# A change to a kernel

A Trainium2 kernel in raw Bass. Each change is traced through the code before it is run; then its result is given, and at the end why.

## The inputs

From the reference program:

~~~python
D_MODEL = 1024
BATCH = 1
SEQ = 512
DEPTH = 1
GLA_HEADS = 4
GLA_DK = D_MODEL // 8
GLA_DV = D_MODEL // 4
GLA_GATE_RANK = 16
GLA_TAU = 16.0
GLA_CHUNK = 64
GLA_K_WIDTH = GLA_HEADS * GLA_DK
GLA_V_WIDTH = GLA_HEADS * GLA_DV
ATT_GROUPS = ((128, 1), (512, 4), (2048, 16))
ATT_HEADS_PER_GROUP = 8
ATT_HEAD_DIM = 64
ATT_BLOCK = 128
ROT_DIM = ATT_HEAD_DIM // 4
ROPE_THETA = 500000.0
ATT_QKV_WIDTH = len(ATT_GROUPS) * ATT_HEADS_PER_GROUP * ATT_HEAD_DIM
ATT_OUT_WIDTH = ATT_HEADS_PER_GROUP * ATT_HEAD_DIM
IN_SPLIT_SIZES = (GLA_K_WIDTH, GLA_K_WIDTH, GLA_V_WIDTH, GLA_V_WIDTH, GLA_GATE_RANK,
                  ATT_QKV_WIDTH, ATT_QKV_WIDTH, ATT_QKV_WIDTH, D_MODEL, D_MODEL)
IN_WIDTH = sum(IN_SPLIT_SIZES)
N_EXPERTS = 32
TOP_K = 4
EXPERT_FF = D_MODEL
SWIGLU_LIMIT = 7.0
SWIGLU_ALPHA = 1.702
MOE_BLOCK = 128
EPS = 1e-5
kernel_name = 'hybrid_gla_dilated_attn_moe'
_drawn_inputs = setup_inputs
def setup_inputs(seed: int = 0) -> dict:
    key = jax.random.key(seed)
    ks = jax.random.split(key, 17)
    def nrm(k, shape, scale):
        return jax.random.normal(k, shape, jnp.float32) * scale
    return {
        'x': nrm(ks[0], (BATCH, SEQ, D_MODEL), 1.0),
        'norm_mix_g': 1.0 + nrm(ks[1], (DEPTH, D_MODEL), 0.02),
        'w_in': nrm(ks[2], (DEPTH, D_MODEL, IN_WIDTH), D_MODEL ** -0.5),
        'gla_gate_up': nrm(ks[3], (DEPTH, GLA_GATE_RANK, GLA_K_WIDTH), GLA_GATE_RANK ** -0.5),
        'gla_gate_bias': nrm(ks[4], (DEPTH, GLA_K_WIDTH), 0.1),
        'gla_norm_g': 1.0 + nrm(ks[5], (DEPTH, GLA_DV), 0.02),
        'w_branch_gla': nrm(ks[6], (DEPTH, GLA_V_WIDTH, D_MODEL), GLA_V_WIDTH ** -0.5),
        'w_branch_att': nrm(ks[7], (DEPTH, ATT_OUT_WIDTH, D_MODEL), ATT_OUT_WIDTH ** -0.5),
        'w_mix_out': nrm(ks[8], (DEPTH, D_MODEL, D_MODEL), D_MODEL ** -0.5),
        'norm_ffn_g': 1.0 + nrm(ks[9], (DEPTH, D_MODEL), 0.02),
        'router_w': nrm(ks[10], (DEPTH, D_MODEL, N_EXPERTS), D_MODEL ** -0.5),
        'router_b': nrm(ks[11], (DEPTH, N_EXPERTS), 0.01),
        'expert_w_gate_up': nrm(ks[12], (DEPTH, N_EXPERTS, D_MODEL, 2 * EXPERT_FF), D_MODEL ** -0.5),
        'expert_b_gate_up': nrm(ks[13], (DEPTH, N_EXPERTS, 2 * EXPERT_FF), 0.01),
        'expert_w_down': nrm(ks[14], (DEPTH, N_EXPERTS, EXPERT_FF, D_MODEL), EXPERT_FF ** -0.5),
        'expert_b_down': nrm(ks[15], (DEPTH, N_EXPERTS, D_MODEL), 0.01),
        'norm_final_g': 1.0 + nrm(ks[16], (D_MODEL,), 0.02),
    }
def setup_inputs(seed=0):
    import zlib
    import numpy as np
    out = dict(_drawn_inputs(seed))
    spreads = {}
    factors = {'expert_b_gate_up': 8.0, 'expert_b_down': 8.0, 'norm_final_g': 2.859}
    for name, (base, spread) in spreads.items():
        noise = np.random.default_rng([zlib.crc32(name.encode()), seed]).standard_normal(out[name].shape)
        drawn = base * np.exp(spread * noise) if base else spread * noise
        out[name] = jnp.asarray(drawn.astype(out[name].dtype))
    for name, factor in factors.items():
        out[name] = (out[name] * factor).astype(out[name].dtype)
    return out
~~~

## The kernel

This version passes the check below. Parts that the changes do not touch are left out, as marked.

~~~python
import math
from contextlib import ExitStack, contextmanager
import numpy as np
import concourse.bass as bass
from concourse import mybir
F32 = mybir.dt.float32
F32R = mybir.dt.float32r
I32 = mybir.dt.int32
U32 = mybir.dt.uint32
ALU = mybir.AluOpType
ACT = mybir.ActivationFunctionType
AX = mybir.AxisListType
P = 128
SEQ, D_MODEL = 512, 1024
NB = SEQ // P
KT = D_MODEL // P
HALF_KT = KT // 2
COLS = 512
# ... lines 19 to 28 left out
QUARTER = P // RES
# ... lines 30 to 41 left out
def shape_constants():
# ... lines 43 to 64 left out
    keep = np.ones((P, GLA_HEADS * SEQ), np.float32)
# ... lines 66 to 72 left out
    e = np.zeros((P, N_EXPERTS), np.float32)
# ... lines 74 to 86 left out
        self.before = self.at + self.n
# ... lines 88 to 91 left out
class Kernel:
    def __init__(self, nc, t):
        self.nc, self.t, self.groups = nc, t, 0
    def sem(self, name):
        handle = self.nc.alloc_semaphore(name=name)
        if self.stage_sems is not None:
            self.stage_sems.append(handle)
        return handle
# ... lines 100 to 109 left out
    def build(self):
        nc = self.nc
        with ExitStack() as top:
# ... lines 113 to 115 left out
            self.chain_sem = {e: self.sem(f"chain_{e}") for e in ("pe", "act", "dve", "pool", "sp")}
            self.chain = {}
            self.loaded = [self.sem(f"chunk_loaded{c}") for c in range(2)]
            self.hi_done = [self.sem(f"chunk_hi_done{c}") for c in range(2)]
            self.lo_done = [self.sem(f"chunk_lo_done{c}") for c in range(2)]
            self.chunk_used = self.sem("chunk0_used")
            self.bank_full = [self.sem(f"bank_full{b}") for b in range(NB)]
            self.bank_free = [self.sem(f"bank_free{b}") for b in range(NB)]
# ... lines 124 to 133 left out
            self.yg_stored, self.yg_back = self.sem("y_gla_stored"), self.sem("y_gla_back")
# ... lines 135 to 138 left out
            with ExitStack() as late:
# ... lines 140 to 142 left out
                with ExitStack() as further:
                    self.further_memory(further)
                with ExitStack() as moe:
                    self.bias_split = self.sb(moe, "bias_hi_lo", [P, 2, COLS], F32R)
                    self.bias_rows = [self.sb(moe, f"bias_rows{u}", [P, COLS]) for u in range(2)]
                    self.bias_in = [self.sem(f"bias_rows_in{u}") for u in range(2)]
                    self.expert_hi = [self.sb(moe, f"expert_hi{j}", [P, 2, self.WIDE], F32R) for j in range(self.SLOTS)]
                    self.expert_lo = [self.sb(moe, f"expert_lo{j}", [P, 2, self.WIDE], F32R) for j in range(self.SLOTS)]
                    self.rowsT = [self.sb(moe, n, [P, KT, P], F32R) for n in ("rowsT_hi", "rowsT_lo")]
                    self.actT = [self.sb(moe, n, [P, KT, P], F32R) for n in ("activationsT_hi", "activationsT_lo")]
                    self.chunk_loaded = [self.sem(f"expert_chunk_loaded{j}") for j in range(self.RING)]
                    self.expert_ring = [self.sb(moe, f"expert_chunk{j}", [P, 2, self.WIDE]) for j in range(self.RING)]
                    self.weight_rows = self.sb(moe, "weights_hi_hi_lo", [P, NB, 3, N_EXPERTS], F32R)
                    self.slot_no = self.sb(moe, "slot_numbers_from_1", [P, P])
                    self.hot = self.sb(moe, "slots_one_hot", [P, NB, P], F32R)
                    self.extra, self.run, self.past, self.ones_e = (
                        self.sb(moe, n, [P, N_EXPERTS]) for n in ("extra_blocks", "extra_sums", "past", "ones_e"))
                    self.far = self.sb(moe, "beyond_first_block", [P, NB, N_EXPERTS])
                    self.none = self.sb(moe, "empty_slot", [P, 1])
                    self.record = self.sb(moe, "choice_token_and_weight", [P, NB, TOP_K, 2])
                    self.address = self.sb(moe, "choice_row_of_table", [P, NB, TOP_K], I32)
                    self.lists = self.sb(moe, "lists_of_experts", [P, N_EXPERTS, 2])
                    self.ones = self.sb(moe, "ones_r", [P, P], F32R)
                    self.index = [self.sb(moe, f"row_index{u}", [P, 1], I32) for u in range(self.UNROLL)]
                    self.weight = [self.sb(moe, f"row_weight{u}", [P, 1]) for u in range(self.UNROLL)]
                    self.moe = {n: self.sem("moe_" + n) for n in (
                        "tables_in", "weight_rows", "weights_turned", "hi", "lo", "slots_free", "gu", "sig", "p", "act",
                        "act_turned", "aT_hi", "aT_lo", "y_out", "scattered", "hot", "listed", "none", "index", "gathered",
                        "x_turned", "x_hi", "x_lo", "cleared", "passed", "weights_out", "hot_turned", "hotT", "y_hi",
                        "y_lo", "totals", "table_cleared", "records", "placed", "lists_in", "half_set", "summed", "squared", "means", "powed", "done")}
                    self.residual_stored, self.normed_stored = self.sem("residual_stored"), self.sem("normed_stored")
                    self.out_stored = self.sem("out_stored")
                    self.total_sb = [self.expert_ring[b // 2][:, b % 2, :] for b in range(NB)]
                    with self.stage() as s:
# ... lines 177 to 182 stand in the diff
        return c
    def mixer(self, stack):
        self.low = self.sb(stack, "att_window0_low_then_y_att_split", [P, KT, SEQ], F32R)
        self.x_hi = self.sb(stack, "xT_hi", [P, KT, SEQ], F32R)
        self.x_lo = self.sb(stack, "xT_lo", [P, KT, SEQ], F32R)
        self.ring(stack)
        with ExitStack() as s:
            self.gla(s)
        self.back = self.sb(stack, "att_qT_then_y_glaT", [P, KT, SEQ])
        self.ya = self.h[:, 0:NB // 2, :].rearrange("p b n -> p (b n)").rearrange("p (k n) -> p k n", n=SEQ)
        with ExitStack() as s:
            self.attention(s)
        self.yg = self.back
        self.gate = self.sb(stack, "gatesT", [P, 2 * KT, SEQ])
        self.yg_split = [self.sb(stack, "y_glaT_" + n, [P, KT, SEQ], F32R) for n in ("hi", "lo")]
        self.ya_split = [self.low[:, at:at + HALF_KT, :] for at in (0, HALF_KT)]
        self.gated = self.sb(stack, "gated_gla", [P, 2, SEQ])
    def ring(self, stack):
        self.raw = [self.sb(stack, f"chunk{c}", [P, HALF_KT, COLS]) for c in range(2)]
        self.whi = [self.sb(stack, f"chunk_hi{c}", [P, HALF_KT, COLS], F32R) for c in range(2)]
        self.wlo = [self.sb(stack, f"chunk_lo{c}", [P, HALF_KT, COLS], F32R) for c in range(2)]
    def load_group(self, sp, g, source):
        for c in range(2):
            sp.wait_ge(self.lo_done[c], g)
            sp.dma_start(self.raw[c][:], source(c)).then_inc(self.loaded[c], 16)
    def split_hi(self, act, g, c):
        act.wait_ge(self.loaded[c], g * 16 + 16)
        act.wait_ge(self.bank_full[NB - 1] if c else self.chunk_used, g)
        act.copy(self.whi[c][:], self.raw[c][:]).then_inc(self.hi_done[c], 1)
    def split_lo(self, dve, g, c):
        dve.wait_ge(self.hi_done[c], g + 1)
        dve.tensor_tensor(self.wlo[c][:], self.raw[c][:], self.whi[c][:].bitcast(F32),
                          ALU.subtract).then_inc(self.lo_done[c], 1)
    def multiply_group(self, pe, g, tokens, weights_stay=False, lhs=None, between=None, ready=None):
# ... lines 217 to 230 left out
    def multiply_block(self, pe, c, b, bank, tokens, weights_stay=False, lhs=None):
        x_hi, x_lo = lhs or (self.x_hi, self.x_lo)
        for kk in range(HALF_KT):
            k = HALF_KT * c + kk
            hi, lo = self.whi[c], self.wlo[c]
            if weights_stay:
                col = slice(b * P, (b + 1) * P)
                passes = ((hi[:, kk, col], x_hi[:, k, :]), (hi[:, kk, col], x_lo[:, k, :]), (lo[:, kk, col], x_hi[:, k, :]))
            else:
                tok = tokens(b)
                passes = ((x_hi[:, k, tok], hi[:, kk, :]), (x_hi[:, k, tok], lo[:, kk, :]), (x_lo[:, k, tok], hi[:, kk, :]))
            for n, (stationary, moving) in enumerate(passes):
                last = pe.matmul(bank, stationary, moving, start=(k == 0 and n == 0), stop=(k == KT - 1 and n == 2))
# ... lines 244 to 249 left out
    @staticmethod
    def block_of(b):
        return slice(b * P, (b + 1) * P)
    @staticmethod
# ... lines 254 to 295 left out
            self.gla_stage(s, qk, v, sg, b_sum, mask, kd, decay)
    def gla_stage(self, stack, qk, v, sg, b_sum, mask, kdT, decay):
        nc, t = self.nc, self.t
        H, L = GLA_HEADS, SEQ
        GROUPS_QK, GROUPS_V, GROUPS_R = 2 * GLA_K_WIDTH // COLS, GLA_V_WIDTH // COLS, GLA_V_WIDTH // COLS
        base = self.groups
        base_r, base_v = base + GROUPS_QK, base + GROUPS_QK + GROUPS_R
        self.groups = base_att = base_v + GROUPS_V
        C, STEPS, LAST_UPDATE = GLA_CHUNK, 2 * NB, N_CHUNKS - 1
        z = kdT
        keep = self.sb(stack, "scan_keep_sb", [P, H * L])
        w_lr = self.sb(stack, "w_lr", [P, KT, P])
        w_lr_split = self.sb(stack, "w_lr_hi_hi_hi_lo", [P, KT, 4, QUARTER], F32R)
        w_rank = w_lr[:, :, 0:GLA_RANK]
        lrT = self.sb(stack, "lrT_hi_lo_hi_rest", [P, L], F32R)
        up = self.sb(stack, "gate_up_four_times", [P, GLA_K_WIDTH])
        up_split = self.sb(stack, "gate_up_hi_hi_lo_hi", [P, GLA_K_WIDTH], F32R)
        part_rows = lambda n: slice(n * QUARTER, (n + 1) * QUARTER)
        bias = self.sb(stack, "gate_bias_col", [P, H])
        g_row = self.sb(stack, "gla_norm_g_row", [P, GLA_DV])
        ss = self.sb(stack, "x_sum_squares", [P, NB])
        rs = self.sb(stack, "x_rstd", [P, NB])
        minus_half = self.sb(stack, "minus_half0", [P, 1])
        x = v
        x_sq = b_sum[:].rearrange("p h n -> p (h n)").rearrange("p (b n) -> p b n", n=D_MODEL)
        g = z[:, 0:2, :].rearrange("p h n -> p (h n)")
        soft = self.yg[:, 0:H, :]
        grow, shrink = self.yg[:, 0:H, :], self.yg[:, H:2 * H, :]
        by_chunk = lambda ap: ap.rearrange("p (c n) -> p c n", n=GLA_CHUNK)
        x_in = [self.sem(f"x_in{b}") for b in range(NB)]
        ident_in, g_in, squared, mean_done, powed = (self.sem(n) for n in (
            "identity_in", "norm_mix_g_in", "x_squared", "x_mean_done", "x_powed"))
        scaled, turned, xh_done, xl_done = (self.sem(n) for n in ("x_scaled", "x_turned", "xh_done", "xl_done"))
# ... lines 329 to 334 stand in the diff
        at = self.sb(stack, "products_masked", [P, 3, 2, P])
        spare = b_sum[:].rearrange("p h n -> p (h n)")
        y = spare[:, 0:4 * GLA_DV].rearrange("p (u j n) -> p u j n", u=2, j=2)
        kd = spare[:, 4 * GLA_DV:6 * GLA_DV].rearrange("p (u j n) -> p u j n", u=2, j=2)
        sq = spare[:, 6 * GLA_DV:].rearrange("p (j n) -> p j n", j=2)
        state_slots = (keep[:, 0:D_MODEL], keep[:, D_MODEL:], w_lr[:].rearrange("p k n -> p (k n)"))
        state = [ap.rearrange("p (h n) -> p h n", n=GLA_DV) for ap in state_slots]
        y_ss = self.sb(stack, "gla_sum_squares", [P, STEPS, 2])
        y_rs = self.sb(stack, "gla_rstd", [P, STEPS, 2])
        S = {n: self.sem("gla_" + n) for n in (
            "cleared", "kd_turned", "kd_out", "products", "masked", "updates", "state_done", "o_full", "y_squared",
            "y_means", "y_powed", "y_done", "y_turned", "y_out")}
        qe, ke = qk[:, 0], qk[:, 1]
        kd_bank, product_bank = self.bank[0], self.bank[1]
        u_of = lambda c, j: self.bank[2 + c % 2][:, j * GLA_DV:(j + 1) * GLA_DV]
        o_of = lambda d, j: self.bank[4 + d % 2][:, j * GLA_DV:(j + 1) * GLA_DV]
        y_bank = lambda d: self.bank[6 + d % 2]
        mask_bits = mask[:].rearrange("p j n -> p (j n)").bitcast(I32)
        place = lambda d: divmod(d, 2)
        cols = lambda j: slice(j * P, (j + 1) * P)
        values = lambda h: slice(h * GLA_DV, (h + 1) * GLA_DV)
        chunks = lambda n: [c for c in (2 * n, 2 * n + 1) if c < LAST_UPDATE]
        states_until = lambda d: 4 * min(d, STEPS - 2) + 2 * max(0, d - STEPS + 2)
        bank_of = lambda i: self.bank[i % NB].rearrange("p (k n) -> p k n", n=P)
        def part_of(x_part, i):
            b, h = divmod(i, 2)
            return x_part[:, HALF_KT * h:HALF_KT * (h + 1), b * P:(b + 1) * P]
        with nc.Block() as block:
            @block.sync
            def _(sp):
                for b in range(NB):
                    sp.dma_start(x[:, b, :], t["x"][0, b * P:(b + 1) * P, :]).then_inc(x_in[b], 16)
                self.load_group(sp, base, self.w_in_chunk(COL_GQ))
# ... lines 368 to 370 left out
                sp.wait_ge(lr_cleared, 2)
# ... lines 372 to 385 left out
            def _(pool):
                link = self.link("pool", pool)
                link(pool.memset(minus_half[:], -0.5))
                pool.memset(up[:], 0.0).then_inc(lr_cleared, 1)
                pool.memset(w_lr_split[:].bitcast(F32), 0.0).then_inc(lr_cleared, 1)
# ... lines 391 to 394 left out
                for d in range(STEPS):
                    pool.wait_ge(S["y_means"], d + 1)
                    pool.tensor_tensor(y_rs[:, d, :], y_ss[:, d, :], minus_half[:, 0:1].to_broadcast([P, 2]),
                                       ALU.pow).then_inc(S["y_powed"], 1)
            @block.tensor
            def _(pe):
# ... lines 401 to 432 left out
                                             start=True, stop=True)
                    last.then_inc(S["updates"], 1)
                def inside_chunks(d):
                    n, pair = place(d)
                    pe.wait_ge(S["masked"], d + 1)
                    if d >= 2:
                        pe.wait_ge(S["y_done"], d - 1)
                    for j in range(2):
                        if n:
                            pe.matmul(o_of(d, j), at[:, d % 3, j, :], v[:, n, values(2 * pair + j)], start=(j == 0), stop=False)
                        else:
                            for c in range(2):
                                rows = slice(c * C, (c + 1) * C)
                                pe.matmul(o_of(d, j)[rows, :], at[:, d % 3, j, rows], v[:, n, values(2 * pair + j)],
                                          start=(j == 0), stop=(c == 0 and j == 1))
                def from_states(d):
                    n, pair = place(d)
                    pe.wait_ge(S["state_done"], states_until(d) + 2)
                    for j in range(2):
                        for c in (2 * n, 2 * n + 1):
                            if c:
                                last = pe.matmul(o_of(d, j)[c % 2 * C:(c % 2 + 1) * C, :],
                                                 qe[:, 2 * pair + j, c * C:(c + 1) * C],
                                                 state[c % 3][:, 2 * pair + j, :], start=False, stop=(j == 1))
                    last.then_inc(S["o_full"], 1)
                def turn_y(d):
                    pe.wait_ge(S["y_done"], d + 1)
                    if d >= 2:
                        pe.wait_ge(S["y_out"], d - 1)
                    for j in range(2):
                        for e in range(2):
                            last = pe.transpose(y_bank(d)[:, cols(2 * j + e)], y[:, d % 2, j, cols(e)], self.ident[:])
                    last.then_inc(S["y_turned"], 1)
# ... lines 466 to 474 stand in the diff
                    for k in range(HALF_KT):
# ... lines 476 to 481 stand in the diff
                for k in range(KT):
                    for n, xT in enumerate((self.x_hi, self.x_lo)):
                        last = pe.matmul(self.bank[4], w_lr_split[:, k].rearrange("p g n -> p (g n)"), xT[:, k, :],
                                         start=(k == 0 and n == 0), stop=(k == KT - 1 and n == 1))
                last.then_inc(lr_full, 1)
                self.run_groups("multiply", pe, base_r, 1, tokens=self.block_of)
                pe.wait_ge(lr_rest, 1)
                pe.wait_ge(up_lo, 1)
                for h in range(H):
                    pe.matmul(self.bank[4 + h], up_split[:, h * P:(h + 1) * P], lrT[:],
                              start=True, stop=True).then_inc(z_full, 1)
                self.run_groups("multiply", pe, base_r + 1, GROUPS_R + GROUPS_V - 1, tokens=self.block_of)
                front(0)
                front(1)
                updates(0)
                for d in range(STEPS):
                    if d + 1 < STEPS:
                        updates(d + 1)
                    if d + 2 < STEPS:
                        front(d + 2)
                    inside_chunks(d)
                    if d >= 2:
                        turn_y(d - 2)
                    from_states(d)
                pe.wait_ge(S["kd_out"], STEPS)
                pe.wait_ge(S["masked"], STEPS)
                pe.wait_ge(S["state_done"], states_until(STEPS))
                self.multiply_group(pe, base_att, self.block_of, between=last_turns)
            @block.scalar
            def _(act):
                link = self.link("act", act)
                act.dma_start(g, t["norm_mix_g"][0:1, :].partition_broadcast(P).rearrange("p a n -> p (a n)")).then_inc(g_in, 16)
                act.dma_start(self.ident[:], t["identity"]).then_inc(ident_in, 16)
                def square(b):
                    act.wait_ge(x_in[b], 16)
                    if b >= 2:
                        act.wait_ge(squared, b - 1)
                    act.activation(x_sq[:, b % 2, :], x[:, b, :], ACT.Square, accum_out=ss[:, b:b + 1]).then_inc(squared, 1)
                square(0)
                square(1)
                for b in range(NB):
                    if b + 2 < NB:
                        square(b + 2)
                    for i in (2 * b, 2 * b + 1):
                        act.wait_ge(turned, i + 1)
                        act.copy(part_of(self.x_hi, i), bank_of(i)).then_inc(xh_done, 1)
                    if b >= 2:
# ... lines 529 to 534 stand in the diff
                                                               qk[:, bass.ds(i, 1), b, :].rearrange("p a n -> p (a n)"),
                                                               self.bank[b]))
                act.wait_ge(lr_full, 1)
                act.copy(lrT[:], self.bank[4]).then_inc(lr_out, 1)
                act.wait_ge(up_in, 64)
                act.copy(up_split[:], up[:]).then_inc(up_hi, 1)
                self.run_groups("hi", act, base_r, GROUPS_R, next_split=True,
                                evacuate=lambda i, b: act.activation(sg[:, b, bass.ds(i * COLS, COLS)],
                                                                     self.bank[b], ACT.Silu))
                act.wait_ge(z_out, H)
                link(act.activation(soft, z[:], ACT.Abs))
                link(act.activation(soft, soft, ACT.Exp, scale=-1.0))
                act.activation(soft, soft, ACT.Ln, bias=1.0).then_inc(soft_done, 1)
                act.wait_ge(scaled, NB)
                def exps(h):
                    act.wait_ge(summed, 1)
                    act.activation(grow[:, h, :], b_sum[:, h, :], ACT.Exp, scale=1.0 / GLA_TAU).then_inc(grown, 1)
                    act.activation(shrink[:, h, :], b_sum[:, h, :], ACT.Exp, scale=-1.0 / GLA_TAU).then_inc(shrunk, 1)
                    act.wait_ge(to_end, h + 1)
                    act.activation(kdT[:, h, :], kdT[:, h, :], ACT.Exp, scale=1.0 / GLA_TAU).then_inc(end_grown, 1)
                for i in range(GROUPS_V):
                    self.split_hi(act, base_v + i + 1, 0)
                    for h in range(2 * i, 2 * i + 2):
                        exps(h)
                    for b in range(NB):
                        act.wait_ge(self.bank_full[b], base_v + i + 1)
                        act.copy(v[:, b, i * COLS:(i + 1) * COLS], self.bank[b]).then_inc(self.bank_free[b], 1)
                    if i + 1 < GROUPS_V:
                        self.split_hi(act, base_v + i + 1, 1)
                def kd_out(d):
                    act.wait_ge(S["kd_turned"], d + 1)
                    if d >= 2:
                        act.wait_ge(S["updates"], d - 1)
                    act.copy(kd[:, d % 2, :, :].rearrange("p j n -> p (j n)"), kd_bank[:, 0:2 * P]).then_inc(S["kd_out"], 1)
# ... lines 569 to 594 left out
            def _(dve):
# ... lines 596 to 600 left out
                def lo(i):
                    dve.wait_ge(xh_done, i + 1)
                    dve.tensor_tensor(part_of(self.x_lo, i), bank_of(i), part_of(self.x_hi, i).bitcast(F32),
# ... lines 604 to 620 left out
                dve.tensor_tensor(w_lr_split[:, :, 3, 0:GLA_RANK], w_rank, w_lr_split[:, :, 0, 0:GLA_RANK].bitcast(F32),
# ... lines 622 to 649 left out
                def gate_rows(i):
                    for b in range(NB):
                        dve.wait_ge(self.bank_free[b], base_r + i + 1)
                        r = sg[:, b, i * COLS:(i + 1) * COLS].rearrange("p (h n) -> p h n", n=GLA_DV)
                        link(dve.tensor_tensor(r, r, g_row[:].unsqueeze(1).to_broadcast([P, COLS // GLA_DV, GLA_DV]), ALU.mult))
# ... lines 655 to 660 left out
                dve.sem_inc(summed, 1)
                for h in range(H):
                    b_c = by_chunk(b_sum[:, h, :])
                    dve.tensor_tensor(by_chunk(kdT[:, h, :]), b_c[:, :, GLA_CHUNK - 1:].to_broadcast([P, N_CHUNKS, GLA_CHUNK]),
# ... lines 665 to 739 left out
    def attention_stage(self, stack, q, k, near, v, mask):
# ... lines 741 to 745 left out
        rope_in, rotated, turned, stored, masks_in = (self.sem("att_" + n) for n in (
            "rope_in", "rotated", "turned", "stored", "masks_in"))
        prod = self.sem("att_rope_products")
# ... lines 749 to 762 left out
        S = {n: self.sem("att_" + n) for n in ("scores", "max_done", "exp_done", "inverted", "probs_done", "probs_turned",
                                               "probsT", "pv_done", "pair_out")}
        mask_in = [self.sem(f"att_mask_in{i}") for i in range(2)]
# ... lines 766 to 769 left out
        with nc.Block() as block:
            @block.sync
            def _(sp):
# ... lines 773 to 788 left out
            def _(pe):
# ... lines 790 to 874 left out
            def _(act):
# ... lines 876 to 933 left out
            def _(dve):
# ... lines 935 to 941 left out
                def rotate(i, qk, at=None):
                    for b in range(NB):
                        heads = row[:, b, :].rearrange("p (h n) -> p h n", n=HEAD_DIM)
                        table = lambda a, n: rope[:, b, a:a + n].unsqueeze(1).to_broadcast([P, ATT_HEADS, n])
# ... lines 946 to 1013 left out
    def mix_and_route(self, stack):
# ... lines 1015 to 1023 left out
        S = {n: self.sem("mix_" + n) for n in ("y_hi", "y_lo", "x_in", "att_gated", "added", "merged_hi", "merged_lo",
                                               "gates_ready")}
        att_full = [self.sem(f"att_branch_full{b}") for b in range(NB)]
# ... lines 1027 to 1051 left out
        before = self.sb(stack, "before_r", [P, P], F32R)
        raw_ones = self.sb(stack, "ones_sb", [P, P])
        ones = self.ones
# ... lines 1055 to 1057 left out
        R = {n: self.sem("route_" + n) for n in ("in", "bias_in", "bias_hi", "bias_lo", "half_set", "squared", "early", "means",
# ... lines 1059 to 1065 left out
        with nc.Block() as block:
            @block.sync
            def _(sp):
# ... lines 1069 to 1111 left out
            def _(pool):
# ... lines 1113 to 1130 left out
            def _(pe):
# ... lines 1132 to 1141 left out
                for c in range(2):
                    pe.wait_ge(self.lo_done[c], base_att + 1)
                    for b in range(NB):
# ... lines 1145 to 1153 left out
                        if c == 0 and b == NB - 1:
                            pe.wait_ge(att_full[b], 1)
                            pe.sem_inc(self.chunk_used, 1)
# ... lines 1157 to 1180 left out
                    if b >= 2 and f == 0:
                        pe.wait_ge(R["read"], b - 1)
                    for k in range(HALF_KT):
                        last = pe.matmul(self.bank[6 + b % 2][:, 0:E], hT[:, b % 2, HALF_KT * f + k, :],
                                         rw[:, HALF_KT * f + k, :], start=(f == 0 and k == 0), stop=(f == 1 and k == HALF_KT - 1))
                    last.then_inc(R["routed"], 1)
                for c, b in ((0, 0), (0, 1), (1, 0), (1, 1), (0, 2)):
                    mix_block(c, b)
                turn(0)
                turn(1)
                mix_block(1, 2)
                router(0)
                router(1)
                turn(2)
                turn(3)
                mix_block(0, 3)
                router(2)
                router(3)
                turn(4)
                turn(5)
                turn(6)
                router(4)
                router(5)
                pe.sem_inc(E_S["slots_free"], self.SLOTS)
                mix_block(1, 3)
                pe.wait_ge(R["prepared"], 2)
                pe.wait_ge(R["selected"], 3)
                for b in range(NB - 1):
                    for a in range(b + 1):
                        last = pe.matmul(self.bank[0][:, b * E:(b + 1) * E], (before if a == b else ones)[:], sel[:, a, :],
                                         start=(a == 0), stop=(a == b))
                last.then_inc(R["ranks"], 1)
                for a in range(NB - 1):
                    pe.matmul(self.bank[1][:, 0:E], ones[:], sel[:, a, :], start=(a == 0), stop=False)
# ... lines 1215 to 1228 stand in the diff
                    return act.activation(gate[:, bass.ds(4 * i + b, 1), :].rearrange("p a n -> p (a n)"),
                                          self.bank[b], ACT.Sigmoid)
                for b in range(NB):
                    act.activation(gate[:, b, :], self.bank[4 + b], ACT.Sigmoid).then_inc(self.bank_free[b], 1)
                self.split_hi(act, base + 1, 1)
                act.copy(ya_hi[:], self.ya[:]).then_inc(S["y_hi"], 1)
                act.wait_ge(self.yg_back, 16)
                act.copy(yg_hi[:], self.yg[:]).then_inc(S["y_hi"], 1)
                self.run_groups("hi", act, base, (1, GATES), next_split=True, evacuate=gate_out)
                for b in range(NB):
                    act.wait_ge(self.bank_free[b], base + GATES)
                act.sem_inc(S["gates_ready"], 1)
                for g in range(base_gla, base_mix + 1):
                    self.split_hi(act, g, 0)
                    self.split_hi(act, g, 1)
                    if g > base_gla:
                        self.merged_hi(act, S, merged, g - 1 - base_gla)
                self.split_hi(act, last_mix, 0)
                self.split_hi(act, last_mix, 1)
                act.wait_ge(R["bias_in"], 4 * 16)
                act.copy(bias[:, 0, :], raw_bias).then_inc(R["bias_hi"], 1)
                act.copy(down_bias[:], raw_down).then_inc(R["bias_hi"], 1)
                def square(b, i):
                    act.wait_ge(self.bank_free[b], base_mix + i + 1)
                    act.wait_ge(self.lo_done[1], last_mix + 1)
                    act.activation(hn[b][:, COLS_OF(i)], h[:, b, COLS_OF(i)], ACT.Square,
                                   accum_out=ss[:, b, i:i + 1]).then_inc(R["squared"], 1)
                def hT_out(n):
                    act.wait_ge(R["turned"], n + 1)
                    act.wait_ge(self.lo_done[0], last_mix + 1)
                    if n >= 4:
                        act.wait_ge(R["routed"], n - 3)
                    at = n % 4 % 2 * HALF_KT
                    act.copy(hT[:, n // 2 % 2, at:at + HALF_KT, :],
# ... lines 1263 to 1294 left out
            def _(dve):
# ... lines 1296 to 1343 left out
                def choose(b):
# ... lines 1345 to 1352 left out
                    link(dve.tensor_tensor(chosen[:, b], e_no[:].unsqueeze(2).to_broadcast([P, E, TOP_K]),
                                           who[:, b, 0:TOP_K].unsqueeze(1).to_broadcast([P, E, TOP_K]), ALU.is_equal))
                    dve.tensor_reduce(sel[:, b, :], chosen[:, b], AX.X, ALU.max).then_inc(R["selected"], 1)
                def weigh(b, n):
# ... lines 1357 to 1360 left out
                    link(dve.tensor_tensor(wsum[:, at, :], ex_all[:, at, :], tot[:, at].unsqueeze(2).to_broadcast([P, n, E]), ALU.mult))
# ... lines 1362 to 1382 left out
                dve.tensor_copy(ones[:], raw_ones[:]).then_inc(R["prepared"], 1)
                dve.tensor_tensor(rw[:], rw[:], gT[:].unsqueeze(2).to_broadcast([P, KT, E]), ALU.mult).then_inc(R["scaled_w"], 1)
                link(dve.tensor_scalar(self.slot_no[:], self.slot_no[:], 1.0, None, ALU.add))
                all_tokens = tok[:].unsqueeze(2).to_broadcast([P, NB, E])
# ... lines 1387 to 1417 left out
                link(dve.scalar_tensor_tensor(out=row_of[:], in0=self.rank[:], scalar=float(E),
                                              in1=e_no[:].unsqueeze(1).to_broadcast([P, NB, E]), op0=ALU.mult, op1=ALU.add))
                link(dve.tensor_tensor(chosen[:], chosen[:], row_of[:].unsqueeze(3).to_broadcast([P, NB, E, TOP_K]), ALU.mult))
                dve.tensor_reduce(self.address[:], chosen[:].rearrange("p b e k -> p b k e"), AX.X, ALU.max).then_inc(E_S["records"], 1)
                dve.tensor_copy(self.record[:, :, :, 0], tok[:].unsqueeze(2).to_broadcast([P, NB, TOP_K])).then_inc(E_S["records"], 1)
                dve.tensor_tensor(self.record[:, :, :, 1], ex[:], tot[:].unsqueeze(2).to_broadcast([P, NB, TOP_K]),
# ... lines 1424 to 1429 left out
    def merged_lo(self, dve, S, merged, m):
        dve.wait_ge(S["merged_hi"], m + 1)
        dve.tensor_tensor(self.x_lo[:, m, :], merged[:, m, :], self.x_hi[:, m, :].bitcast(F32),
# ... lines 1433 to 1462 left out
    def list_hot(self, dve, e):
        dve.wait_ge(self.moe["listed"], min(e, 2))
        dve.tensor_tensor(self.hot[:], self.slot_no[:].unsqueeze(1).to_broadcast([P, NB, P]),
                          self.rank[:, :, bass.ds(e, 1)].to_broadcast([P, NB, P]), ALU.is_equal).then_inc(self.moe["hot"], 1)
# ... lines 1467 to 1481 left out
    def list_place(self, pool, b, j, last):
        pool.sem_inc(self.moe["passed"], 1)
# ... lines 1484 to 1492 left out
    def gather(self, pool, e, u, first=False):
# ... lines 1494 to 1496 left out
        pool.sem_inc(self.moe["passed"], 1)
        pool.indirect_dma_start(self.h[:, 0, :], None, self.normed, bass.IndirectOffsetOnAxis(ap=self.index[u][:, 0:1], axis=0),
                                bounds_check=self.last_row, oob_is_err=False).then_inc(self.moe["gathered"], 16)
    def further_places(self, dve):
# ... lines 1501 to 1514 left out
        link(dve.tensor_tensor(self.place[:], self.rank[:], extra[:].unsqueeze(1).to_broadcast([P, NB, E]), ALU.add))
        link(dve.tensor_tensor(self.place[:], self.place[:], far[:], ALU.mult))
        link(dve.tensor_scalar(self.place[:], self.place[:], -1.0, None, ALU.add))
    def experts(self, stack):
# ... lines 1519 to 1522 left out
        (x_hi, x_lo), (a_hi, a_lo) = self.rowsT, self.actT
# ... lines 1524 to 1534 left out
        S = self.moe
        total_in = [self.sem(f"total_in{b}") for b in range(NB)]
# ... lines 1537 to 1542 left out
        def scatter(pool, e, u, first=False):
# ... lines 1544 to 1546 left out
            pool.sem_inc(S["passed"], 1)
# ... lines 1548 to 1574 left out
        def gate_up_bias(pe, e0, i=0):
            pe.wait_ge(self.bias_in[e0 % 2], 32 * (i * self.UNROLL // 2) + 32 * (e0 // 2 + 1))
            for m, bank in enumerate(h_banks):
                at = slice(m * (P // 4), (m + 1) * (P // 4))
                pe.matmul(bank, self.ones[at, :], self.bias_rows[e0 % 2][at, :].bitcast(F32R), start=True, stop=False)
        def gate_up_chunk(pe, c, i, k, rows_hi=x_hi, rows_lo=x_lo):
# ... lines 1581 to 1604 left out
        def body_pe(pe, e0, i):
            e, more = i * self.UNROLL + e0, e0 < E - 2
            for q in range(BODY):
                c = self.body_chunk(e0, q)
                if q == 0:
                    pe.wait_ge(S["x_lo"], 2 * e + 4)
# ... lines 1611 to 1669 left out
        def body_dve(dve, e0, i):
            e, more = i * self.UNROLL + e0, e0 < E - 2
            for q in range(BODY):
                lo(dve, self.body_chunk(e0, q), i)
                if q == 0:
                    if e0:
                        turned_lo(dve, e + 1, S["x_hi"], S["x_lo"], x_hi, x_lo)
# ... lines 1677 to 1690 left out
        def further_experts(dve):
            link = self.link("dve", dve)
            link(dve.tensor_tensor(cmp[:], self.past[:].unsqueeze(1).to_broadcast([P, self.FURTHER, E]),
                                   starts[:].unsqueeze(2).to_broadcast([P, self.FURTHER, E]), ALU.is_le))
# ... lines 1695 to 1724 left out
        with nc.Block() as block:
            @block.sync
            def _(sp):
                sp.dma_start(starts[:], t["block_starts"]).then_inc(S["tables_in"], 16)
                sp.dma_start(self.h[:, 3, :], t["norm_final_g"].unsqueeze(0).partition_broadcast(P).rearrange("p a n -> p (a n)")
# ... lines 1730 to 1762 left out
            def _(pool):
# ... lines 1764 to 1793 left out
            def _(act):
# ... lines 1795 to 1823 left out
            def _(dve):
                lo(dve, 0)
                turned_lo(dve, 0, S["x_hi"], S["x_lo"], a_hi, a_lo)
# ... lines 1827 to 1834 left out
                for c in range(SLOTS, GU):
                    lo(dve, c)
                    if c == GU - 2:
                        turned_lo(dve, 1, S["x_hi"], S["x_lo"], x_hi, x_lo)
                swiglu_in(dve, 0, GU - 1, 0, first=True)
                over_bodies(dve, body_dve)
                first = self.body_chunk(LAST, 0)
                turned_lo(dve, LAST, S["aT_hi"], S["aT_lo"], x_hi, x_lo)
                for c in range(first, first + 4):
                    lo(dve, c)
                dve.wait_ge(S["hot_turned"], 1)
                dve.tensor_copy(hotT[:], self.bank[6].rearrange("p (b n) -> p b n", n=P)).then_inc(S["hotT"], 1)
                for m, bank in enumerate(last_banks):
                    at = slice(m * COLS, (m + 1) * COLS)
                    dve.wait_ge(S["y_hi"], m + 1)
                    dve.scalar_tensor_tensor(out=y_lo[:, at], in0=bank, scalar=weight[LAST % self.UNROLL][:, 0:1],
                                             in1=y_hi[:, at].bitcast(F32), op0=ALU.mult,
                                             op1=ALU.subtract).then_inc(S["y_lo"], 1)
                def mean(b):
                    dve.wait_ge(S["squared"], b + 1)
                    dve.tensor_scalar(ss[:, b:b + 1], ss[:, b:b + 1], 1.0 / D_MODEL, EPS, ALU.mult,
                                      ALU.add).then_inc(S["means"], 1)
                add_total(dve, 0)
                add_total(dve, 1)
                mean(0)
                for b in range(NB):
                    if b + 2 < NB:
                        add_total(dve, b + 2)
                    if b + 1 < NB:
                        mean(b + 1)
                    dve.wait_ge(S["powed"], b + 1)
                    for at in (slice(0, D_MODEL),) if b < NB - 1 else (slice(0, COLS), slice(COLS, D_MODEL)):
                        dve.scalar_tensor_tensor(out=fin[b][:, at], in0=self.total_sb[b][:, at], scalar=rs[:, b:b + 1],
                                                 in1=self.h[:, 3, at], op0=ALU.mult, op1=ALU.mult).then_inc(S["done"], 1)
                further_dve(dve)
# ... lines 1870 to 1876 stand in the diff
                    if c == 5:
                        turn_rows(pe, 1)
                    if c == 1:
                        pe.wait_ge(S["index"], 2)
                        list_rows(pe, 1)
                    if c == 2:
                        pe.wait_ge(S["weight_rows"], 3)
                        for b in range(NB):
                            last = pe.transpose(self.bank[5][0:3 * E, b * P:(b + 1) * P],
# ... lines 1886 to 1891 stand in the diff
                pe.wait_ge(S["gu"], 2 * E)
                for q in range(4):
                    down_chunk(pe, first + q, 0, q, banks=last_banks, acts=self.rowsT)
                pe.wait_ge(S["hot"], 3)
                for b in range(NB):
                    last = pe.transpose(self.bank[6][:, b * P:(b + 1) * P], hot[:, b, :].bitcast(F32), self.ident[:])
                last.then_inc(S["hot_turned"], 1)
                pe.wait_ge(S["weights_out"], 1)
                bias_products(pe, 0)
                pe.wait_ge(S["y_out"], 2 * LAST)
                bias_products(pe, 1)
                pe.wait_ge(S["hotT"], 1)
                hi_products(pe, 0)
                bias_products(pe, 2)
                hi_products(pe, 1)
                hi_products(pe, 2)
                for b in range(3):
                    lo_products(pe, b)
                bias_products(pe, 3)
                hi_products(pe, 3)
                lo_products(pe, 3)
                further_pe(pe)
    def further_memory(self, stack):
        E, W, RING = N_EXPERTS, self.WIDE, 4
        F = self.further = {}
        F["ring"] = [self.sb(stack, f"further_chunk{j}", [P, 2, W]) for j in range(RING)]
        F["bias"] = self.sb(stack, "further_biases", [E, 2 * W])
        F["rows"] = self.sb(stack, "further_rows", [P, W])
        F["xT"] = self.sb(stack, "further_rowsT", [P, KT, P])
        F["gv"], F["uv"], F["sg"], F["a"] = (self.sb(stack, "further_" + n, [P, FF]) for n in ("gate", "up", "sigmoid", "act"))
        F["aT"] = self.sb(stack, "further_actT", [P, KT, P])
        F["y"] = self.sb(stack, "further_out", [P, W])
        F["hot"] = self.sb(stack, "further_one_hot", [P, NB, P], F32R)
# ... lines 1925 to 1936 left out
    def further_blocks(self):
# ... lines 1938 to 1945 left out
        S = {n: self.sem("further_" + n) for n in (
# ... lines 1947 to 1949 left out
        total, total_in = self.total_sb, self.sem("further_total_in")
        loaded = [self.sem(f"further_loaded{j}") for j in range(RING)]
# ... lines 1952 to 1991 left out
        def further_pool(pool):
# ... lines 1993 to 1998 left out
            def body(i):
                pool.wait_ge(S["index"], 2 * i + 2)
                pool.sem_inc(S["passed"], 1)
# ... lines 2002 to 2004 left out
                pool.sem_inc(S["passed"], 1)
# ... lines 2006 to 2009 left out
                pool.sem_inc(S["passed"], 1)
# ... lines 2011 to 2036 left out
        def further_dve(dve):
            def body(i):
                e = expert_of(dve, i)
                dve.wait_ge(S["scattered"], 16 * i)
                dve.tensor_tensor(place[:], self.place[:, :, bass.ds(e, 1)].rearrange("p b a -> p (b a)"),
                                  starts[:, bass.ds(i, 1)].to_broadcast([P, NB]), ALU.subtract).then_inc(S["place"], 1)
                dve.wait_ge(S["place"], i + 1)
                dve.tensor_tensor(hot[:], slot_no[:].unsqueeze(1).to_broadcast([P, NB, P]),
                                  place[:].unsqueeze(2).to_broadcast([P, NB, P]), ALU.is_equal).then_inc(S["hot"], 1)
                dve.tensor_copy(pick[:], one[0:E, bass.ds(e, 1)].to_broadcast([E, P])).then_inc(S["picked"], 1)
# ... lines 2047 to 2074 left out
        def further_pe(pe):
            pe.sem_inc(S["used"], RING)
# ... lines 2077 to 2082 left out
            def body(i):
# ... lines 2084 to 2095 left out
                for j in range(N):
# ... lines 2097 to 2114 left out
                    if j == 2 * self.PER_HALF - 1:
                        pe.wait_ge(S["used"], N * i + j + 1 + RING)
                        pe.sem_inc(S["h_full"], 1)
                pe.wait_ge(S["used"], N * i + N + RING)
                pe.sem_inc(S["y_full"], 1)
# ... lines 2120 to 2136 left out
~~~

## The check

Each version is built for the chip and then run in the instruction-level simulator with its race detector on. The run must end, and the outputs must be finite and agree with the reference within bounds. A version can fail by a data race, a semaphore race, a deadlock, NaN or inf, wrong values, a read of memory that it has not written, or a refusal by the build. The simulator fills memory that was never written with NaN and refuses most reads of bytes that still belong to an earlier tile. The race detector takes semaphore waits and drains, with what follows from them, as order. Queue order serves between TensorE's matmuls and transposes, except in the row-tile case below; on another engine it does not order a compute instruction's write after an earlier compute instruction's read, whatever the distance. It also counts as data races, when nothing orders them, two engines on one PSUM bank and 32-partition quadrant, reads included; two matmuls from different row tiles of one tiling mode into one bank and quadrant; and two Pool instructions in which different Q7 cores both read or both write the same 16 partitions, the cores being counted from each operand's start partition. A wait on an engine's compute instruction covers its earlier compute instructions. Most reads of SBUF or PSUM bytes last written under another tensor's name are refused, padding included.

## Change 1, to the kernel above

~~~diff
--- before.py
+++ after.py
@@ -177,6 +177,11 @@
                         self.mix_and_route(s)
                     with self.stage() as s:
                         self.experts(s)
+    @staticmethod
+    def idle_products(pe, bank, stationary, moving, n):
+        for _ in range(n):
+            last = pe.matmul(bank, stationary, moving, start=True, stop=True)
+        return last
     def link(self, name, engine):
         c = self.chain.setdefault(name, Chain(engine, self.chain_sem[name]))
         c.engine = engine
@@ -329,6 +334,7 @@
         small_in, lr_in, mask_in = self.sem("gla_small_in"), self.sem("w_lr_in"), self.sem("gla_mask_in")
         lr_hi, lr_lo, lr_full, lr_out, lr_rest = (self.sem(n) for n in ("lr_hi_done", "lr_lo_done", "lr_full", "lr_out", "lr_rest"))
         lr_cleared, up_in, up_hi, up_lo = (self.sem(n) for n in ("lr_cleared", "gate_up_in", "gate_up_hi", "gate_up_lo"))
+        zeros_read = self.sem("zeros_read")
         z_full, z_out, soft_done = (self.sem(n) for n in ("z_full", "z_out", "soft_done"))
         summed, to_end, grown, shrunk, end_grown, kd_done, decays_done = (self.sem("gla_" + n) for n in (
             "summed", "to_end", "grown", "shrunk", "end_grown", "kd_done", "decays_done"))
@@ -466,9 +472,16 @@
                 def last_turns():
                     turn_y(STEPS - 2)
                     turn_y(STEPS - 1)
+                zeros = w_lr_split[:].rearrange("p k g n -> p (k g n)")
+                def no_work(n):
+                    return self.idle_products(pe, self.bank[7], zeros[:, 0:P], zeros[:, 0:COLS], n)
+                pe.wait_ge(lr_cleared, 2)
+                no_work(22)
                 pe.wait_ge(ident_in, 16)
                 for i in range(2 * NB):
                     b, h = divmod(i, 2)
+                    if b and not h:
+                        no_work(4)
                     pe.wait_ge(scaled, b + 1)
                     if i >= NB:
                         pe.wait_ge(xl_done, i - NB + 1)
@@ -476,6 +489,7 @@
                         last = pe.transpose(self.bank[i % NB][:, k * P:(k + 1) * P],
                                             x[:, b, (HALF_KT * h + k) * P:(HALF_KT * h + k + 1) * P], self.ident[:])
                     last.then_inc(turned, 1)
+                no_work(14).then_inc(zeros_read, 1)
                 pe.wait_ge(xl_done, 2 * NB)
                 self.run_groups("multiply", pe, base, GROUPS_QK, weights_stay=True)
                 pe.wait_ge(lr_lo, 1)
@@ -529,6 +543,7 @@
                         self.split_hi(act, base, b - 2)
                 act.wait_ge(lr_in, 16)
                 act.wait_ge(lr_cleared, 2)
+                act.wait_ge(zeros_read, 1)
                 act.copy(w_lr_split[:, :, 0:3, 0:GLA_RANK], w_rank.unsqueeze(2).to_broadcast([P, KT, 3, GLA_RANK])).then_inc(lr_hi, 1)
                 self.run_groups("hi", act, base, GROUPS_QK, next_split=True,
                                 evacuate=lambda i, b: act.copy(qk[:, i, b, :] if isinstance(i, int) else
@@ -1215,14 +1230,20 @@
                 turn(7)
                 router(6)
                 router(7)
+                ones_four_times = ones[:].unsqueeze(1).to_broadcast([P, NB, P])
+                def no_work(n):
+                    self.idle_products(pe, self.bank[6].rearrange("p (b n) -> p b n", n=P), ones[:], ones_four_times, n)
+                no_work(4)
                 pe.wait_ge(R["selected"], 4)
                 pe.matmul(self.bank[1][:, 0:E], before[:], sel[:, NB - 1, :], start=False, stop=True).then_inc(R["ranks"], 1)
                 for a in range(NB):
                     last = pe.matmul(self.bank[7][:, 0:E], ones[:], sel[:, a, :], start=(a == 0), stop=(a == NB - 1))
                 last.then_inc(R["ranks"], 1)
+                no_work(4)
                 pe.wait_ge(R["pairs"], NB)
                 pe.wait_ge(R["hT_out"], 7)
                 self.list_rows(pe, 0)
+                no_work(24)
             @block.scalar
             def _(act):
                 def gate_out(i, b):
@@ -1870,7 +1891,11 @@
             @block.tensor
             def _(pe):
                 gate_up_bias(pe, 0)
+                ones_four_times = self.ones[:].unsqueeze(1).to_broadcast([P, NB, P])
+                def no_work(bank, n):
+                    self.idle_products(pe, bank.rearrange("p (b n) -> p b n", n=P), self.ones[:], ones_four_times, n)
                 turn_rows(pe, 0)
+                no_work(self.bank[5], 4)
                 pe.wait_ge(S["x_lo"], 2)
                 for c in range(GU):
                     gate_up_chunk(pe, c, 0, c, a_hi, a_lo)
@@ -1886,6 +1911,8 @@
                                                 self.weight_rows[:, b, :, :].rearrange("p a n -> p (a n)").bitcast(F32),
                                                 self.ident[:])
                         last.then_inc(S["weights_turned"], 1)
+                pe.wait_ge(S["x_lo"], 4)
+                no_work(self.bank[6], 8)
                 over_bodies(pe, body_pe)
                 first = self.body_chunk(LAST, 0)
                 pe.wait_ge(S["aT_lo"], 2 * E)
~~~

### Trace

1. The hunks in order.
   - `idle_products` is a new static helper. It issues n matmuls with start and stop both True and returns the last.
   - GLA allocates the semaphore `zeros_read`.
   - GLA's PE waits for `lr_cleared` 2, then runs 22 idle products into bank 7, 4 more before each of blocks 1 to 3, and 14 after the transposes. The last of the 14 increments `zeros_read`.
   - GLA's ACT waits for `zeros_read` 1 before it writes `w_lr_split`.
   - The routing stage runs 4, 4 and 24 idle products of `ones` into bank 6.
   - The expert stage runs 4 into bank 5 after `turn_rows(pe, 0)`. It then waits for `x_lo` 4 and runs 8 into bank 6.

2. GLA operands. `w_lr_split` is `[P, KT, 4, QUARTER]` in F32R, so a row flattens to 8*4*32 = 1024 elements. `zeros[:, 0:P]` is 128 columns and `zeros[:, 0:COLS]` is 512. The output bank holds 512 fp32, which is exactly one 2 KiB bank. Are the bytes written before the first read? `pool.memset(w_lr_split[:].bitcast(F32), 0.0).then_inc(lr_cleared, 1)` is the second increment after the one on `up`, and the PE waits for 2. All 1024 elements are zero under that tensor's own name. The later matmul on `w_lr_split[:, k]` also reads memset-only padding as F32R, because only columns 0:16 of each quarter are filled. The kind of operand is therefore not new.

3. Writes after these reads. Could ACT or DVE overwrite the zeros while an idle product reads them? ACT writes parts 0:3 only after `act.wait_ge(zeros_read, 1)`, which sits on the last of the 14. TensorE matmuls complete in program order, so this covers the 22 and the 12 as well. DVE's write of part 3 reads part 0, which ACT produces. Its exact wait is left out, but it must follow `lr_hi`, and that follows `zeros_read`. The printed lines show no other writer.

4. Does `zeros_read` close a cycle? The PE reaches the 14 after transpose i=7, which needs `scaled` 4 and `xl_done` 4. Before its new wait, ACT has already issued all eight copies, the last with `act.wait_ge(turned, 8)`. The old `lr_hi` thus already depended on transpose 7. The new wait adds only 14 matmuls that wait for nothing, so no new edge leads back to ACT. The initial wait on `lr_cleared` depends on Pool memsets at the head of its queue. In the printed lines those wait for nothing, so it is met.

5. Bank 7 in GLA. The transposes use `self.bank[i % NB]`, banks 0 to 3. The low-rank product uses bank 4. The z products use banks 4 to 7 with start=True, later on the same queue. `y_bank` comes later still. Does another engine touch bank 7 before `z_full`? Printed readers of that time use banks 0 to 3 and `self.bank[4]`. Queue order serves between the TensorE writes, and both are full-array matmuls, so there is no row-tile conflict.

6. Return values. GLA's `no_work` returns the matmul, so `.then_inc(zeros_read, 1)` works. The other two definitions return nothing, and nothing is chained onto them.

7. Routing, first 4 products. The output is `bank[6]` viewed as [P, 4, 128], and the moving operand is `ones` broadcast to [P, 4, 128] with a zero step. That gives 512 columns, within the limit, and partitions stay in dim 0. `ones` is written by `dve.tensor_copy(ones[:], raw_ones[:]).then_inc(R["prepared"], 1)`, and the PE has passed `pe.wait_ge(R["prepared"], 2)` and already multiplied by it.

8. Could bank 6 still hold unread logits? `bank[6 + b % 2]` gives bank 6 for b=0 and b=2, and bank 7 for b=1 and b=3. Block 2 comes from `router(4)` and `router(5)`. After those, the PE executes `pe.wait_ge(R["selected"], 3)`, the third choice, which exists only once block 2's logits have been read. That wait precedes the idle products. `router(6)` and `router(7)` write bank 7, which the idle products leave alone. The line that reads the logits is left out, but the data flow carries the order.

9. Accumulation across the idle products. Bank 1 has a group open: start at a=0, stop=False, finished by `before` and block 3. The Trainium skill's PSUM page says `first_mm` clears bits only in the bank it writes, across its quadrants. Idle products in bank 6 leave bank 1's bits alone. The second 4 follow the bank 7 ranks, which DVE may be reading. That is bank 7 against bank 6, so no collision.

10. The last 24 after `list_rows(pe, 0)`. If that helper wrote bank 6, its list would be destroyed or would collide with its reader. Its body is left out. The `hT_out` 7 wait does not name its bank either. No printed line puts the list in bank 6, and the expert stage later uses bank 6 for the transposed one-hot. This stays unresolved, with nothing printed against it.

11. Expert stage, 4 products into bank 5. `gate_up_bias` opens groups in the four `h_banks`, whose numbers are left out, and `turn_rows(pe, 0)` fills banks that `turned_lo` reads. Would bank 5 be one of either? The passing code transposes the weight rows into `self.bank[5]` at c=2, while all four gate/up banks are accumulating, so bank 5 is none of `h_banks`. At c=2 those transposes follow `x_lo` 2, so they would not by themselves exclude a turn bank. The new wait for `x_lo` 4 before bank 6 fits turn banks of 6 and 7. Previous-stage readers of bank 5 end with the stage. The bias matmuls use 32-row tiles in other banks, so they share no bank with these idle products.

12. Expert stage, 8 products into bank 6. `pe.wait_ge(S["x_lo"], 4)` means both halves of expert 1 have been split by DVE, and x_lo comes after x_hi, so ACT's reads are done too. Is it a new wait? `body_pe` at e=0, q=0 begins with `pe.wait_ge(S["x_lo"], 2 * e + 4)`, which is also 4. DVE reaches `turned_lo(dve, 1, ...)` at c = GU-2, before `swiglu_in`, and the PE has issued all GU chunks before its own wait. No deadlock is added. Activation transposes come later, on the same queue. SwiGLU reads the `h_banks`. The weight transposes sit in bank 5.

13. Weighing. No certain fault appears. The `zeros_read` handshake is complete, the counts match waits already present, and every idle product overwrites a bank whose shown readers are done. The riskiest access is the bank 6 write in routing, closed for logits by `pe.wait_ge(R["selected"], 3)`. The remaining risk lies in the left-out bank choices of `list_rows` and `turn_rows`. The forecast is a pass.

Verdict before the run: it passes the check (chance of passing: 82 in 100).

### Result

The version passed the check. It also gave the right result on a Trainium2 chip.

## Why change 1 passed

A near version failed with a data race:

~~~text
RaceCondition: Single-core race (core 0)
WRITE(w_lr_hi_hi_hi_lo) without proper synchronization with prior op READ(w_lr_hi_hi_hi_lo) which is PE instruction #80, but this WRITE is only synchronized with PE instructions through #66.
Prior Instruction I-255 :  PE Matmult out=[dt.float32@psum_set+3584:[[4096, 128], [1, 512]]] in=[dt.float32r@w_lr_hi_hi_hi_lo_set:[[1024, 128], [1, 512]], dt.float32r@w_lr_hi_hi_hi_lo_set:[[1024, 128], [1, 128]]] start_tensor_calc=True stop_tensor_calc=True tile_size=(128, 128) tile_position=(0, 0) 
[cut]
~~~

From that version to this one:

~~~diff
--- before.py
+++ after.py
@@ -181,5 +181,6 @@
     def idle_products(pe, bank, stationary, moving, n):
         for _ in range(n):
-            pe.matmul(bank, stationary, moving, start=True, stop=True)
+            last = pe.matmul(bank, stationary, moving, start=True, stop=True)
+        return last
     def link(self, name, engine):
         c = self.chain.setdefault(name, Chain(engine, self.chain_sem[name]))
@@ -474,5 +475,5 @@
                 zeros = w_lr_split[:].rearrange("p k g n -> p (k g n)")
                 def no_work(n):
-                    self.idle_products(pe, self.bank[7], zeros[:, 0:P], zeros[:, 0:COLS], n)
+                    return self.idle_products(pe, self.bank[7], zeros[:, 0:P], zeros[:, 0:COLS], n)
                 pe.wait_ge(lr_cleared, 2)
                 no_work(22)
@@ -489,6 +490,5 @@
                                             x[:, b, (HALF_KT * h + k) * P:(HALF_KT * h + k + 1) * P], self.ident[:])
                     last.then_inc(turned, 1)
-                no_work(14)
-                pe.sem_inc(zeros_read, 1)
+                no_work(14).then_inc(zeros_read, 1)
                 pe.wait_ge(xl_done, 2 * NB)
                 self.run_groups("multiply", pe, base, GROUPS_QK, weights_stay=True)
~~~

The easiest place to break is ACT's copy into `w_lr_split[:, :, 0:3, 0:GLA_RANK]`, which overwrites zeros that the idle products still read. It holds because `no_work(14).then_inc(zeros_read, 1)` puts the increment on the last matmul, ahead of `act.wait_ge(zeros_read, 1)`. TensorE matmuls complete in program order, so the wait covers the earlier idle products too.

The near version used `pe.sem_inc(zeros_read, 1)` instead. The Trainium skill's PSUM page states that a sequencer-only semaphore instruction waits for prior instructions to be dispatched, not completed, so its increment can fire while matmuls are in flight; a completion signal belongs on the engine instruction.

The message agrees: the prior read is a matmul at `psum_set+3584`, which is 7 × 512, bank 7. The write was ordered only through PE #66, while the read was #80, a gap of exactly 14. Before the last group come 22 + 12 idle products and 8 × 4 = 32 transposes, 66 in all, so #66 is likely the last transpose, covered by `turned`. The message gives the read but not the writing instruction; ACT's copy is the likely one. The deciding rule comes from the skill page and fits the message.

The trace in hindsight. Step 3 decided it: it placed `zeros_read` on the last of the 14 and used in-order matmul completion to cover the 22 and 12. Step 6 rightly saw that GLA's `no_work` must return the matmul. Step 2's 1024 elements took a quarter of 32 from left-out constants; the near version's message prints the row step as 1024. Steps 3, 5, 8, 10, 11 and 12 rested partly on left-out lines: DVE's wait, readers of banks 5 to 7, the bodies of `list_rows` and `turn_rows`, and the numbers of `h_banks`. The passing run settles these doubts for the checker, and the correct chip run shows no harm there. The trace did not weigh a bare `pe.sem_inc` as the risky alternative.

To carry over. When added matmuls read a buffer that another engine later overwrites, check that the semaphore increment sits on the last of those matmuls or on a later one, not on a bare `sem_inc` after them with no wait for them or drain in between.
